# A change to a kernel

A Trainium2 kernel in Tile. Each change is traced through the code before it is run; then its result is given, and at the end why.

## The inputs

From the reference program:

~~~python
D_MODEL = 2048
BATCH = 1
SEQ = 256
DEPTH = 1
M_HEADS = 8
M_QK_DIM = 128
M_V_DIM = 256
M_CHUNK = 64
CONV_K = 4
M_QK = M_HEADS * M_QK_DIM
M_V = M_HEADS * M_V_DIM
D_HEADS = 8
D_QK_DIM = 128
D_V_DIM = 2 * D_QK_DIM
D_Q = D_HEADS * 2 * D_QK_DIM
D_V = D_HEADS * D_V_DIM
Q_BLOCK = 128
D_FF = -(-8 * D_MODEL // 768) * 256
EPS = 1e-6
IN_SIZES = (M_QK, M_QK, M_V, M_V, M_HEADS, M_HEADS, D_Q, D_Q, D_V, D_MODEL, D_MODEL)
N_IN = sum(IN_SIZES)
kernel_name = "hybrid_mlstm_diffattn_gated_block"
_drawn_inputs = setup_inputs
def setup_inputs(seed: int = 0) -> dict:
    key = jax.random.key(seed)
    ks = jax.random.split(key, 24)
    nrm = lambda k, shape, s: jax.random.normal(k, shape, jnp.float32) * s
    L = DEPTH
    f_bias = jnp.linspace(3.0, 6.0, M_HEADS, dtype=jnp.float32)[None, :] + nrm(ks[6], (L, M_HEADS), 0.1)
    return {
        "x": nrm(ks[0], (BATCH, SEQ, D_MODEL), 1.0),
        "attn_norm_w": 1.0 + nrm(ks[1], (L, D_MODEL), 0.02),
        "w_in": nrm(ks[2], (L, D_MODEL, N_IN), D_MODEL ** -0.5),
        "conv_w": nrm(ks[3], (L, CONV_K, 2 * M_QK), CONV_K ** -0.5),
        "conv_b": nrm(ks[4], (L, 2 * M_QK), 0.01),
        "b_igate": nrm(ks[5], (L, M_HEADS), 0.1),
        "b_fgate": f_bias,
        "mlstm_norm_w": 1.0 + nrm(ks[7], (L, M_V), 0.02),
        "lambda_q1": nrm(ks[8], (L, D_QK_DIM), 0.1),
        "lambda_k1": nrm(ks[9], (L, D_QK_DIM), 0.1),
        "lambda_q2": nrm(ks[10], (L, D_QK_DIM), 0.1),
        "lambda_k2": nrm(ks[11], (L, D_QK_DIM), 0.1),
        "diff_norm_w": 1.0 + nrm(ks[12], (L, D_V), 0.02),
        "w_branch_m": nrm(ks[13], (L, M_V, D_MODEL), M_V ** -0.5),
        "w_branch_d": nrm(ks[14], (L, D_V, D_MODEL), D_V ** -0.5),
        "w_out": nrm(ks[15], (L, D_MODEL, D_MODEL), D_MODEL ** -0.5),
        "ffn_norm_w": 1.0 + nrm(ks[16], (L, D_MODEL), 0.02),
        "w_ffn_gate": nrm(ks[17], (L, D_MODEL, D_FF), D_MODEL ** -0.5),
        "w_ffn_up": nrm(ks[18], (L, D_MODEL, D_FF), D_MODEL ** -0.5),
        "w_ffn_down": nrm(ks[19], (L, D_FF, D_MODEL), D_FF ** -0.5),
        "final_norm_w": 1.0 + nrm(ks[20], (D_MODEL,), 0.02),
    }
def setup_inputs(seed=0):
    import zlib
    import numpy as np
    out = dict(_drawn_inputs(seed))
    spreads = {}
    factors = {'attn_norm_w': 2.947,
     'conv_b': 62.071,
     'b_igate': 200.0,
     'mlstm_norm_w': 81.374,
     'lambda_k1': 2.859,
     'diff_norm_w': 64.996,
     'ffn_norm_w': 12.69,
     'final_norm_w': 23.781}
    for name, (base, spread) in spreads.items():
        noise = np.random.default_rng([zlib.crc32(name.encode()), seed]).standard_normal(out[name].shape)
        drawn = base * np.exp(spread * noise) if base else spread * noise
        out[name] = __import__('jax').numpy.asarray(drawn.astype(out[name].dtype))
    for name, factor in factors.items():
        out[name] = (out[name] * factor).astype(out[name].dtype)
    return out
~~~

## The kernel

This version passes the check below. Parts that the changes do not touch are left out, as marked.

~~~python
# ... lines 1 to 4 stand in the diff
from concourse._compat import with_exitstack
from concourse.masks import make_identity
F32 = mybir.dt.float32
F32R = mybir.dt.float32r
I32 = mybir.dt.int32
AF = mybir.ActivationFunctionType
ALU = mybir.AluOpType
AX = mybir.AxisListType
P = 128
S = 256
TT = S // P
D = 2048
NK = D // P
NH = 8
DK = 128
DV = 256
DFF = 5632
CONV_K = 4
EPS = 1e-6
LAM_INIT = 0.8 - 0.6 * math.exp(-0.3 * 0)
NEG = -1.0e30
OFF_MQ, OFF_MK, OFF_MV, OFF_MO = 0, 1024, 2048, 4096
# ... lines 27 to 36 stand in the diff
)
N_WARM = (6, 2)
TURN = {"q0", "k0", "hm1", "hm2", "hm3", "dq", "dk", "hd3", "y", "x1", "x1last", "g", "glast4"}
@with_exitstack
def hybrid_block(ctx, tc, x, attn_norm_w, w_in, conv_w, conv_b, b_igate, b_fgate, mlstm_norm_w,
                 lambda_q1, lambda_k1, lambda_q2, lambda_k2, diff_norm_w, w_branch_m, w_branch_d,
                 w_out, ffn_norm_w, w_ffn_gate, w_ffn_up, w_ffn_down, final_norm_w, out):
    nc = tc.nc
    PS = bass.MemoryType.PSUM
    traced0 = len(nc.cur_bb.bb.instructions)
    cp = ctx.enter_context(tc.tile_pool(name="cp", bufs=1))
    wp = ctx.enter_context(tc.tile_pool(name="wp", bufs=5))
    c4p = ctx.enter_context(tc.tile_pool(name="c4p", bufs=N_C4))
# ... lines 50 to 69 stand in the diff
            return t
# ... lines 71 to 76 stand in the diff
            for t in list(self.active):
                if t[0] > 0:
                    t[0] -= 1
                    continue
                try:
                    t[0] = next(t[1]) or 0
                except StopIteration:
                    t[2] = True
                    self.active.remove(t)
                    for q in self.lanes.values():
                        if q and q[0] is t:
                            q.pop(0)
        def until(self, cond, what=""):
            while not cond():
# ... lines 91 to 102 stand in the diff
    def three(o, a, b, first, last):
        nc.tensor.matmul(o, lhsT=a[0], rhs=b[0], start=first, stop=False)
        nc.tensor.matmul(o, lhsT=a[0], rhs=b[1], start=False, stop=False)
# ... lines 106 to 112 stand in the diff
        if scale_col is None:
            h = hi[:, 2 * pr:2 * pr + 2]
            nc.scalar.copy(out=h, in_=ps)
            nc.vector.tensor_tensor(out=lo[:, 2 * pr:2 * pr + 2], in0=ps, in1=h.bitcast(F32),
                                    op=ALU.subtract)
        else:
            for j in range(2):
                k = 2 * pr + j
                nc.scalar.activation(out=hi[:, k], in_=ps[:, j], func=AF.Identity, scale=scale_col(4 * g + k))
            for j in range(2):
                k = 2 * pr + j
                nc.vector.scalar_tensor_tensor(out=lo[:, k], in0=ps[:, j], scalar=scale_col(4 * g + k),
                                               in1=hi[:, k].bitcast(F32), op0=ALU.mult, op1=ALU.subtract)
    def across_task(kind, tile, dst, g, scale_col=None, rate=2):
        if kind in TURN:
            yield from turn_task(tile, dst, g, scale_col, rate)
        else:
            yield from transpose_task(lambda tt, j: tile[:, tt, j * P:(j + 1) * P], dst, g, scale_col)
    def transpose_task(src, dst, g, scale_col=None):
        yield 2
        dst.alloc(g)
        transpose_half(src, dst, g, 0, scale_col)
        yield 2
        transpose_half(src, dst, g, 1, scale_col)
        dst.ready[g] = True
# ... lines 138 to 144 left out
                yield
    def turn_task(src, dst, g, scale_col=None, rate=2):
        yield 1
        y = c4([P, 4, 4, TT, 32], "turned")
        for tt in range(TT):
            nc.vector.transpose(out=y[:, :, :, tt].rearrange("p b k s -> p k b s"),
                                in_=src[:, tt].rearrange("p (k b f) -> p k b f", k=4, f=32))
# ... lines 152 to 162 stand in the diff
            def i(k, n):
                return t[:, :, TT * k:TT * (k + n)].rearrange("p a u s -> p u a s")
            def o(x, k, n):
                return x[:, k:k + n].rearrange("p k (t a s) -> p (k t) a s", t=TT, s=32)
            if scale_col is None:
                nc.scalar.copy(out=o(hi, k, 2), in_=i(k, 2))
                nc.vector.tensor_tensor(out=o(lo, k, 2), in0=i(k, 2), in1=o(hi, k, 2).bitcast(F32), op=ALU.subtract)
            else:
                for j in (k, k + 1):
                    nc.scalar.activation(out=o(z, j, 1), in_=i(j, 1), func=AF.Identity, scale=scale_col(4 * g + j))
                nc.scalar.copy(out=hi[:, k:k + 2], in_=z[:, k:k + 2])
                nc.vector.tensor_tensor(out=lo[:, k:k + 2], in0=z[:, k:k + 2], in1=hi[:, k:k + 2].bitcast(F32),
# ... lines 175 to 180 stand in the diff
        def __init__(self, xt, w, c0, kts, name, done, first_kt=0):
            self.xt, self.done, self.name, self.k0, self.c0, self.kts = xt, done, name, first_kt, c0, kts
# ... lines 183 to 193 stand in the diff
                for j in range(0, len(g), 2):
                    self.units.append((p, len(self.groups) - 1, j))
            p.units = list(range(p.unit0, len(self.units)))
        def load(self, hook=None):
# ... lines 198 to 213 stand in the diff
                if p.by_token:
                    hi, lo = c4([P, 2, 512], "wht", F32R), c4([P, 2, 512], "wlt", F32R)
                else:
                    hi = wp.tile([P, 2, 512], F32R, tag="wh", name=f"wh_{p.name}")
                    lo = wp.tile([P, 2, 512], F32R, tag="wl", name=f"wl_{p.name}")
                self.parts[self.nsplit] = (hi, lo)
            hi, lo = self.parts[self.nsplit]
            r = self.raw[gi][:, j + i:j + i + step]
            nc.scalar.copy(out=hi[:, i:i + step], in_=r)
            nc.vector.tensor_tensor(out=lo[:, i:i + step], in0=r, in1=hi[:, i:i + step].bitcast(F32),
                                    op=ALU.subtract)
            self.part += step
            if self.part == 2:
                self.part = 0
                self.nsplit += 1
                if j == 2:
                    del self.raw[gi]
                    self.load()
        def split_to(self, u):
            while self.nsplit <= min(u, len(self.units) - 1):
# ... lines 234 to 240 stand in the diff
            for u in p.units:
                _, gi, j = feed.units[u]
                kts = feed.groups[gi][1][j:j + 2]
                if p.ahead:
                    feed.split_to(u + p.ahead)
                for i, kt in enumerate(kts):
                    if kt in p.hooks:
                        p.hooks[kt]()
                    hi, lo = feed.parts[u]
                    g = (kt - p.k0) // 4
                    side.until(lambda: p.xt.ready[g], p.name)
                    b = (hi[:, i], lo[:, i])
                    if p is first and kt == 0:
                        for n, (xi, wi) in enumerate(((0, 0), (1, 0), (0, 1))):
                            for tt in tts:
                                nc.tensor.matmul(acc[tt], lhsT=p.xt.get(0, tt)[xi], rhs=b[wi], start=n == 0, stop=False)
                    else:
                        for tt in tts:
                            three(acc[tt], p.xt.get(kt - p.k0, tt), b, kt == p.kts[0], kt == p.kts[-1])
                    side.tick()
            if p.by_token:
                p.done(acc, tts[0])
        if not p.by_token:
            p.done(acc)
    def rsqrt(v, n, name):
# ... lines 266 to 271 left out
        nc.vector.tensor_scalar(out=y.bitcast(I32), in0=iv, scalar1=-1.0, scalar2=1597463007.0,
                                op0=ALU.mult, op1=ALU.add)
        for i in range(3):
# ... lines 275 to 281 left out
            nc.vector.scalar_tensor_tensor(out=y2, in0=t, scalar=1.5, in1=y, op0=ALU.add, op1=ALU.mult)
            y = y2
        return y
    def mean_sq(ss, n, parts, name):
        v = small([P, n], f"ms_{name}")
        nc.vector.tensor_reduce(out=v, in_=ss, axis=AX.X, op=ALU.add)
        v2 = small([P, n], f"ms2_{name}")
        nc.vector.tensor_scalar(out=v2, in0=v, scalar1=1.0 / parts, scalar2=EPS,
                                op0=ALU.mult, op1=ALU.add)
        return v2
    def square_sum(src, acc):
        junk = t2([P, 512], "junk")
        nc.scalar.activation(out=junk[:, 0:src.shape[-1]], in_=src, func=AF.Square, accum_out=acc)
    allk = list(range(NK))
    XT = Split(4, "xt")
# ... lines 297 to 300 left out
    def load_x(c, i, n):
        m = 512 // n
        t = c4([P, TT, m], f"x{c}")
        nc.sync.dma_start(out=t, in_=x_v[c][:, :, i * m:(i + 1) * m])
        xs.setdefault(c, []).append(t)
# ... lines 306 to 309 left out
    nwa = c4([80, P], "nwa")
    nwb = c4([64, P], "nwb")
    rows = lambda v: v.rearrange("(r c) -> r c", c=P)
    nc.scalar.dma_start(out=nwa[0:16, :], in_=rows(attn_norm_w[0]))
    wz = c4([P, P], "wz")
# ... lines 315 to 317 left out
    warm = small([P, 1], "warm", bufs=1)
    nc.scalar.activation(out=warm, in_=ident[:, 0:1], func=AF.Square)
    mask_st = cp.tile([P, S], F32, name="mask_st")
# ... lines 321 to 329 left out
    attn_col = lambda kt: nw[:, kt:kt + 1]
    ffn_col = lambda kt: nw[:, 16 + kt:17 + kt]
    mn_col = lambda kt: nw[:, 32 + kt:33 + kt]
    dn_col = lambda kt: nw[:, 48 + kt:49 + kt]
    cb_col = lambda ft: nw[:, 64 + ft:65 + ft]
    cw_col = lambda j, ft: cw[:, j * 16 + ft:j * 16 + ft + 1]
    ssx = small([P, TT, 8], "ssx", bufs=1)
    nc.vector.memset(ssx, 0.0)
    def warm_up(n):
        wps = accp.tile([P, 512], F32, tag="acc", name="ps_warm")
        for _ in range(n):
            nc.tensor.matmul(wps[:, 0:P], lhsT=wz, rhs=wz, start=True, stop=True)
    def xt_half(c, pr, step):
        if pr == 0:
            XT.alloc(c)
        for k in (2 * pr, 2 * pr + 1):
            ps = trp.tile([P, 512], F32, tag="tr", name="ps_x") if k % 2 == 0 else at()
            for tt in range(TT):
                nc.tensor.transpose(ps[:, tt * P:(tt + 1) * P], x_cols(c, k)[:, tt], ident)
            hi, sc = XT.hi[c][:, k], attn_col(4 * c + k)
# ... lines 350 to 354 left out
        XT.ready[c] = True
    def x_squares(c):
        for tt in range(TT):
# ... lines 358 to 360 left out
        def f():
            c, j = kt // 4, kt % 4
            if kt < 2:
                xt_half(0, kt, 1)
                if kt == 0:
                    warm_up(N_WARM[1])
            if c < 3 and j >= 2:
                xt_half(c + 1, j - 2, 2)
            if j == 1 and c > 0:
                x_squares(c - 1)
            if kt == 14:
                feed.split_to(first.unit0 + 8)
                x_squares(3)
                rs1.append(rsqrt(mean_sq(ssx, TT, D, "x"), TT, "x"))
                feed.split_to(first.unit0 + 9)
        return f
    params = []
    def param_task():
# ... lines 379 to 383 left out
        ps = trp.tile([P, 512], F32, tag="tr", name="ps_nw")
# ... lines 385 to 391 left out
        for tt in range(TT):
# ... lines 393 to 395 left out
        for tt in range(TT):
# ... lines 397 to 401 left out
        for tt in range(TT):
# ... lines 403 to 405 left out
    def gates_load():
        raw = c4([P, NK, 16], "wg_raw")
# ... lines 408 to 412 left out
    def gates_task():
        raw, bg = wg_raw
# ... lines 415 to 431 left out
        ps = at()
        for tt in range(TT):
# ... lines 434 to 437 left out
        ps = at()
        for kt in allk:
# ... lines 440 to 482 left out
    def conv_task(tok, ft0, dst):
# ... lines 484 to 487 left out
        if dst.name in TURN:
            t = c4([P, 4, S], "turned")
            yield from turn(tok, t)
        for pr in range(2):
            y = t2([P, 2, S], "cv")
            if dst.name in TURN:
                ps = t[:, 2 * pr:2 * pr + 2]
            else:
                ps = trp.tile([P, 2, S], F32, tag="tr", name="ps_cv")
# ... lines 497 to 519 left out
        dst.ready[0] = True
# ... lines 521 to 544 left out
        nc.scalar.copy(out=ph, in_=pt)
# ... lines 546 to 548 left out
        for tt in range(TT):
# ... lines 550 to 554 left out
        for tt, o in enumerate(os):
            nc.vector.tensor_scalar(out=dn[:, tt, 0:1], in0=o[:, DV:DV + 1], scalar1=-1.0, scalar2=None, op0=ALU.mult)
        for tt, o in enumerate(os):
# ... lines 558 to 560 left out
        for tt, o in enumerate(os):
# ... lines 562 to 564 left out
        for tt in range(TT):
# ... lines 566 to 582 left out
        while not (all(t[2] for t in ts) and g in so):
# ... lines 584 to 587 left out
        for tt in range(TT):
# ... lines 589 to 598 left out
    def conv_done(side_name, half):
        def f(acc):
            tok = tokens_of(acc, "cv")
            dst = Split(1, f"{side_name}{half}")
            qk[side_name] = dst
            side.push("conv", conv_task(tok, (0 if side_name == "q" else 8) + 4 * half, dst))
        return f
    def mv_done(g):
        def f(acc):
            hi = vap.tile([P, TT, 2, DV + 2], F32R, tag="va", name="vah")
            lo = vap.tile([P, TT, 2, DV + 2], F32R, tag="va", name="val")
            values_of(acc, hi, lo)
            for tt in range(TT):
                nc.gpsimd.tensor_copy(out=hi[:, tt, :, DV:DV + 2], in_=one0[:, 0])
                nc.gpsimd.tensor_copy(out=lo[:, tt, :, DV:DV + 2], in_=one0[:, 1])
            side.push("groups", mlstm_group(g, qk["q"], qk["k"], (hi, lo)))
        return f
    def mo_done(g):
        def f(acc):
            t = c4([P, TT, 512], "so")
            sigmoid_of(acc, t)
            so[g] = t
# ... lines 621 to 623 left out
        def f(acc):
            t = c4([P, TT, 512], name)
            sigmoid_of(acc, t)
            dst.append(t)
        return f
    def bm_done(c):
        def f(acc):
            for tt in range(TT):
                nc.vector.tensor_tensor(out=ys[c][:, tt], in0=acc[tt], in1=ys[c][:, tt], op=ALU.mult)
        return f
    nlam = cp.tile([P, 1], F32, name="nlam")
    def lambda_task():
        lamt = c4([P, 4, DK], "lamt")
        for i, l in enumerate((lambda_q1, lambda_k1, lambda_q2, lambda_k2)):
            nc.sync.dma_start(out=lamt[:, i], in_=l[0].partition_broadcast(P))
        yield 8
        lsum = small([P, 2], "lsum", bufs=1)
        for i in range(2):
            nc.vector.tensor_tensor(out=lamt[:, 2 * i], in0=lamt[:, 2 * i], in1=lamt[:, 2 * i + 1], op=ALU.mult)
            nc.vector.tensor_reduce(out=lsum[:, i:i + 1], in_=lamt[:, 2 * i], axis=AX.X, op=ALU.add)
        yield 1
        lexp = small([P, 2], "lexp", bufs=1)
        nc.scalar.activation(out=lexp, in_=lsum, func=AF.Exp)
        yield 1
        nc.vector.scalar_tensor_tensor(out=nlam, in0=lexp[:, 1:2], scalar=-LAM_INIT, in1=lexp[:, 0:1],
                                       op0=ALU.add, op1=ALU.subtract)
    SCL = DK ** -0.5
    hdT = Split(4, "hdT")
    def diff_head(j, q, k, dv, hd, ssq):
        prs, zss = [], []
        for tt in range(TT):
            n = P * (tt + 1)
            sc = atp.tile([P, 2, S], F32, tag="at", name="ps_at")
            pr = t2([P, 2, S], "pr")
            mx = small([P, 2], "mx")
            for c in range(2):
                three(sc[:, c, 0:n], parts_of(q, 2 * j + c, slice(tt * P, (tt + 1) * P)),
                      parts_of(k, 2 * j + c, slice(0, n)), True, True)
            if tt:
                nc.scalar.copy(out=pr[:, :, 0:P], in_=sc[:, :, 0:P])
            for c in range(2):
                nc.vector.tensor_tensor(out=pr[:, c, n - P:n], in0=sc[:, c, n - P:n], in1=mask_ts, op=ALU.add)
# ... lines 666 to 669 left out
            for c in range(2):
                nc.scalar.activation(out=pr[:, c, 0:n], in_=pr[:, c, 0:n], func=AF.Exp, scale=SCL,
                                     bias=mx[:, c:c + 1], accum_out=zs[:, c:c + 1])
            prs.append(pr)
            zss.append(zs)
        yield 1
        for tt in range(TT):
# ... lines 677 to 683 left out
            nc.vector.scalar_tensor_tensor(out=pr[:, 0, 0:n], in0=pr[:, 0, 0:n], scalar=rz[:, 0:1],
                                           in1=pr[:, 1, 0:n], op0=ALU.mult, op1=ALU.add)
            yield
        yield 4
        psa = trp.tile([P, 512], F32, tag="tr", name="ps_aT")
        for tt in range(TT):
# ... lines 690 to 692 left out
        ah = t2([P, 384], "ah", F32R)
        al = t2([P, 384], "al", F32R)
        nc.scalar.copy(out=ah, in_=psa[:, 0:384])
        nc.vector.tensor_tensor(out=al, in0=psa[:, 0:384], in1=ah.bitcast(F32), op=ALU.subtract)
        del prs
        yield 4
        for tt in range(TT):
            o = at()
            for sb in range(tt + 1):
                c = (tt + sb) * P
                three(o[:, 0:DV], (ah[:, c:c + P], al[:, c:c + P]), (dv[0][:, sb, j], dv[1][:, sb, j]),
                      sb == 0, sb == tt)
            nc.scalar.copy(out=hd[:, tt, j], in_=o[:, 0:DV])
            yield 1
            square_sum(hd[:, tt, j], ssq[:, 2 * tt + j:2 * tt + j + 1])
    def diff_group(g, q, k, dv):
        while not (q.ready[0] and k.ready[0]):
            yield
        hd = c4([P, TT, 2, DV], "hd")
        ssq = small([P, 4], "ssq")
        ts = []
        for j in range(2):
            ts.append(side.spawn(diff_head(j, q, k, dv, hd, ssq)))
            yield 2
        while not all(t[2] for t in ts):
# ... lines 718 to 721 left out
        for tt in range(TT):
# ... lines 723 to 726 left out
        side.push("across", across_task(f"hd{g}", hd.rearrange("p t h d -> p t (h d)"), hdT, g, dn_col))
    def feat_done(side_name):
        def f(acc):
            tok = tokens_of(acc, "dqk")
            dst = Split(1, f"d{side_name}")
            qk[side_name] = dst
            side.push("conv", across_task("d" + side_name, tok, dst, 0, rate=2))
# ... lines 734 to 745 stand in the diff
    r2 = lambda tt: rs2[0][:, tt:tt + 1]
    def bd_done(c):
        def f(acc):
            s = sgd[c]
            for tt in range(TT):
                nc.vector.tensor_tensor(out=s[:, tt], in0=acc[tt], in1=s[:, tt], op=ALU.mult)
                nc.vector.tensor_tensor(out=s[:, tt], in0=ys[c][:, tt], in1=s[:, tt], op=ALU.add)
            ys[c] = None
            t = c4([P, TT, 512], f"x1_{c}")
            nc.sync.dma_start(out=t, in_=x_v[c])
            x1.append(t)
            side.push("tr", across_task("y" if c < 3 else "ylast", s, yT, c, None, 2 if c < 3 else 4))
        return f
    def wo_done(c):
        def f(acc):
            t = x1[c]
            for tt in range(TT):
                nc.vector.tensor_tensor(out=t[:, tt], in0=acc[tt], in1=t[:, tt], op=ALU.add)
            side.push("tr", across_task("x1" if c < 3 else "x1last", t, x1T, c, ffn_col, 2 if c < 3 else 4))
            side.push("sq", wo_squares(c))
        return f
    def wo_squares(c):
        yield 4
        for tt in range(TT):
            square_sum(x1[c][:, tt], ss1[:, tt, c:c + 1])
            yield
        if c == 3:
# ... lines 773 to 794 stand in the diff
        for i in range(2):
            t = c4([P, 2, 512], f"fw{i}")
            nc.sync.dma_start(out=t.rearrange("p a b -> p (a b)"),
                              in_=final_norm_w[1024 * i:1024 * (i + 1)].partition_broadcast(P))
            fw.append(t)
    def fd_done(c, last):
        def f(acc):
            for tt in range(TT):
                nc.vector.tensor_tensor(out=x1[c][:, tt], in0=acc[tt], in1=x1[c][:, tt], op=ALU.add)
# ... lines 804 to 809 stand in the diff
        yield 1
        for tt in range(TT):
            square_sum(x1[c][:, tt], ss2[:, tt, c:c + 1])
            yield
            weigh(c, tt)
            yield
        if c == 2:
            for tt in range(TT):
                s = small([P, 1], f"s3_{tt}", bufs=1)
                nc.vector.tensor_reduce(out=s, in_=ss2[:, tt, 0:3], axis=AX.X, op=ALU.add)
                nc.vector.tensor_scalar(out=s, in0=s, scalar1=1.0 / D, scalar2=EPS, op0=ALU.mult, op1=ALU.add)
                s3.append(s)
    s3 = []
    def final_done(acc, tt):
        t = x1[3][:, tt]
        side.until(lambda: len(s3) == TT)
        nc.vector.tensor_tensor(out=t, in0=acc[tt], in1=t, op=ALU.add)
        sq = small([P, 1], f"sq_{tt}", bufs=1)
        square_sum(t, sq)
        sd, v, hv, r0, h, r = (small([P, 1], f"f{i}") for i in range(6))
        nc.scalar.activation(out=sd, in_=sq, func=AF.Sqrt, scale=1.0 / D, bias=s3[tt])
        nc.vector.tensor_scalar(out=v, in0=sq, scalar1=1.0 / D, scalar2=s3[tt], op0=ALU.mult, op1=ALU.add)
# ... lines 832 to 834 left out
        nc.vector.scalar_tensor_tensor(out=r, in0=h, scalar=1.5, in1=r0, op0=ALU.add, op1=ALU.mult)
        for c in range(4):
            o = x1[c][:, tt]
            if c == 3:
                nc.vector.scalar_tensor_tensor(out=o, in0=o, scalar=r, in1=fw[1][:, 1], op0=ALU.mult, op1=ALU.mult)
            elif c == 2:
                nc.scalar.activation(out=o, in_=o, func=AF.Identity, scale=r)
# ... lines 842 to 845 left out
    prods = []
    def add(xt, wt, c0, kts, name, done, first_kt=0):
        p = Product(xt, wt, c0, kts, name, done, first_kt)
        prods.append(p)
        return p
    def add_named(name):
        kind, i = name[:2], int(name[2:])
        if kind in ("mq", "mk"):
            return add(XT, w, (OFF_MQ if kind == "mq" else OFF_MK) + 512 * i, allk, name, conv_done(kind[1], i))
        if kind == "bm":
            return add(hmT, w_branch_m[0], 512 * i, allk, name, bm_done(i))
        if kind == "bd":
            return add(hdT, w_branch_d[0], 512 * i, allk, name, bd_done(i))
# ... lines 859 to 862 left out
        }[kind]
        return add(XT, w, off + 512 * i, allk, name, done)
    for name in ORDER.split():
        add_named(name)
    first = prods[0]
    first.ahead, first.steps = 0, {0: 1, 4: 2, 8: 2}
    first.hooks = {kt: start_hook(kt) for kt in allk}
# ... lines 870 to 883 stand in the diff
    warm_up(N_WARM[0])
    for c in range(2):
        load_x(c, 0, 2)
        feed.load(lambda j: load_x(c, 1, 2) if j == 2 else None)
    load_x(2, 0, 1)
    feed.load()
    load_x(3, 0, 1)
    ps = trp.tile([P, 512], F32, tag="tr", name="ps_nwa")
    nc.tensor.transpose(ps[:, 0:16], nwa[0:16, :], ident[0:16, 0:16])
    nc.vector.tensor_copy(out=nw[:, 0:16], in_=ps[:, 0:16])
    one0 = cp.tile([P, 2, 2, 2], F32, name="one0")
    nc.gpsimd.memset(one0[:, 0], 1.0)
    nc.gpsimd.memset(one0[:, 1], 0.0)
    for p in prods:
        if p is first:
            side.push("param", param_task())
        if p.name == "mk0":
            gates_load()
# ... lines 902 to 908 stand in the diff
    for i in nc.cur_bb.bb.instructions[traced0:]:
        before = last_on.get(i.engine)
        if before is not None:
            tc.add_manual_dep(i, before.name,
                              mybir.DependencyInfo(mybir.DependencyClass.NoSync, mybir.DependencyReason.DATA),
                              reason="program order")
        last_on[i.engine] = i
_INS = ['x', 'attn_norm_w', 'w_in', 'conv_w', 'conv_b', 'b_igate', 'b_fgate', 'mlstm_norm_w',
        'lambda_q1', 'lambda_k1', 'lambda_q2', 'lambda_k2', 'diff_norm_w', 'w_branch_m', 'w_branch_d',
        'w_out', 'ffn_norm_w', 'w_ffn_gate', 'w_ffn_up', 'w_ffn_down', 'final_norm_w']
_OUTS = [((1, 256, 2048), 'float32')]
def kernel(**inputs):
    import numpy as _np
    import concourse.bacc as _bacc
    import concourse.tile as _tile
    from concourse import mybir as _mybir
    from concourse.bass_utils import run_bass_kernel_spmd as _run
    nc = _bacc.Bacc("TRN2", target_bir_lowering=False, num_devices=1)
    arrays, args = {}, []
    for name in _INS:
        a = _np.ascontiguousarray(inputs[name])
        arrays[f"in_{name}_dram"] = a
        args.append(nc.dram_tensor(f"in_{name}_dram", a.shape, _mybir.dt.from_np(a.dtype), kind="ExternalInput").ap())
    for i, (shape, dtype) in enumerate(_OUTS):
        dt = _mybir.dt.from_np(_np.dtype(dtype))
        args.append(nc.dram_tensor(f"out_{i}_dram", shape, dt, kind="ExternalOutput").ap())
# ... lines 935 to 937 left out
    got = tuple(r.results[0][f"out_{i}_dram"] for i in range(len(_OUTS)))
    return got[0]
~~~

## The check

Each version is built for the chip and then run in the instruction-level simulator with its race detector on. The run must end, and the outputs must be finite and agree with the reference within bounds. A version can fail by a data race, a semaphore race, a deadlock, NaN or inf, wrong values, a read of memory that it has not written, or a refusal by the build. The simulator fills memory that was never written with NaN and refuses most reads of bytes that still belong to an earlier tile. Tile gives a tile its slot at its first write; tiles of one tag take their slots in the order in which the code first writes them, while other ready work may be reordered; a deadlock over slots is found when the kernel is built.

## Change 1, to the kernel above

~~~diff
--- before.py
+++ after.py
@@ -1,4 +1,5 @@
 import math
+from contextlib import ExitStack
 import concourse.bass as bass
 import concourse.tile as tile
 from concourse import mybir
@@ -27,10 +28,11 @@
 OFF_MI = 6144
 OFF_DQ, OFF_DK, OFF_DV = 6160, 8208, 10256
 OFF_GM, OFF_GD = 12304, 14352
-N_C4 = 25
+N_C4 = 23
 N_T2 = 9
+N_RAW = 4
 AHEAD = 4
-TURN_WAIT = 6
+TURN_OUT, TURN_BACK = 4, 4
 ORDER = (
     "mq0 mk0 mo0 mo1 mv0 mv1 mq1 mk1 mo2 mo3 mv2 mv3 gm0 gm1 gm2 gm3 bm0 bm1 bm2 bm3 "
     "dq0 dk0 dv0 dq1 dk1 dv1 dq2 dk2 dv2 dq3 dk3 dv3 gd0 gd1 gd2 gd3 bd0 bd1 bd2 bd3"
@@ -50,20 +52,32 @@
     vap = ctx.enter_context(tc.tile_pool(name="vap", bufs=4))
     smp = ctx.enter_context(tc.tile_pool(name="smp", bufs=4))
     drp = ctx.enter_context(tc.tile_pool(name="drp", bufs=3, space=bass.MemoryType.DRAM))
-    accp = ctx.enter_context(tc.tile_pool(name="accp", bufs=4, space=PS))
-    trp = ctx.enter_context(tc.tile_pool(name="trp", bufs=2, space=PS))
-    atp = ctx.enter_context(tc.tile_pool(name="atp", bufs=2, space=PS))
+    banks = ExitStack()
+    ctx.enter_context(banks)
+    accp = banks.enter_context(tc.tile_pool(name="accp", bufs=4, space=PS))
+    trp = banks.enter_context(tc.tile_pool(name="trp", bufs=2, space=PS))
+    atp = banks.enter_context(tc.tile_pool(name="atp", bufs=2, space=PS))
+    late = []
     def c4(shape, name, dt=F32):
         return c4p.tile(shape, dt, tag="c4", name=name)
+    def c4v(shape, name, dt=F32):
+        return vap.tile(shape, dt, tag="va", name=name)
     def small(shape, name, dt=F32, bufs=4):
         return smp.tile(shape, dt, tag=name, name=name, bufs=bufs)
     def t2(shape, name, dt=F32):
         return smp.tile(shape, dt, tag="t2", name=name, bufs=N_T2)
     def at():
         return atp.tile([P, 512], F32, tag="at", name="ps_at")
+    def bank(name):
+        if late:
+            return late[0].tile([P, 512], F32, tag="bank", name=name)
+        return accp.tile([P, 512], F32, tag="acc", name=name)
+    def feed_forward_banks():
+        banks.close()
+        late.append(ctx.enter_context(tc.tile_pool(name="bankp", bufs=8, space=PS)))
     class Side:
         def __init__(self):
-            self.active, self.lanes = [], {}
+            self.active, self.lanes, self.n = [], {}, 0
         def spawn(self, gen):
             t = [0, gen, False]
             self.active.append(t)
@@ -71,6 +85,7 @@
         def push(self, lane, gen):
             self.lanes.setdefault(lane, []).append(gen)
         def tick(self):
+            self.n += 1
             for q in self.lanes.values():
                 if q and (not isinstance(q[0], list)):
                     q[0] = self.spawn(q[0])
@@ -91,12 +106,31 @@
                 self.tick()
     side = Side()
     class Split:
-        def __init__(self, n4, name):
+        def __init__(self, n4, name, sums=()):
             self.hi, self.lo, self.ready, self.name = [None] * n4, [None] * n4, [False] * n4, name
+            self.sums, self.shi, self.slo, self.get_tile = sums, {}, {}, c4
         def alloc(self, g):
-            self.hi[g] = c4([P, 4, S], f"{self.name}h{g}", F32R)
-            self.lo[g] = c4([P, 4, S], f"{self.name}l{g}", F32R)
+            self.hi[g] = self.get_tile([P, 4, S], f"{self.name}h{g}", F32R)
+            self.lo[g] = self.get_tile([P, 4, S], f"{self.name}l{g}", F32R)
             return self.hi[g], self.lo[g]
+        def add_up(self, g, block):
+            z = c4([P, 4, 2, P], "sums")
+            out = [z[:, i] if len(block(0, 0).shape) == 3 else z[:, i].rearrange("p j (a s) -> p j a s", s=32)
+                   for i in range(4)]
+            a11, a12, a21, a22 = (block(t, h) for t in range(2) for h in range(2))
+            for o, x, y, op in ((out[0], a12, a22, ALU.add), (out[1], a21, a22, ALU.subtract),
+                                (out[2], out[0], a21, ALU.subtract), (out[3], a11, out[2], ALU.subtract)):
+                nc.vector.tensor_tensor(out=o, in0=x, in1=y, op=op)
+            self.shi[g] = c4([P, 4, 2, P], f"{self.name}sh{g}", F32R)
+            self.slo[g] = c4([P, 4, 2, P], f"{self.name}sl{g}", F32R)
+            nc.scalar.copy(out=self.shi[g], in_=z)
+            nc.vector.tensor_tensor(out=self.slo[g], in0=z, in1=self.shi[g].bitcast(F32), op=ALU.subtract)
+        def quarter(self, g, what, j):
+            if what in ("a", "b", "c", "d"):
+                i = "abcd".index(what)
+                return self.shi[g][:, i, j], self.slo[g][:, i, j]
+            t, h = what
+            return self.get(4 * g + 2 * h + j, t)
         def get(self, kt, tt):
             sl = slice(tt * P, (tt + 1) * P)
             return self.hi[kt // 4][:, kt % 4, sl], self.lo[kt // 4][:, kt % 4, sl]
@@ -106,7 +140,10 @@
         nc.tensor.matmul(o, lhsT=a[1], rhs=b[0], start=False, stop=last)
     def transpose_half(src, dst, g, pr, scale_col=None):
         hi, lo = dst.hi[g], dst.lo[g]
-        ps = trp.tile([P, 2, S], F32, tag="tr", name="ps_tr")
+        if late:
+            ps = late[0].tile([P, 2, S], F32, tag="bank", name="ps_tr")
+        else:
+            ps = trp.tile([P, 2, S], F32, tag="tr", name="ps_tr")
         for j in range(2):
             for tt in range(TT):
                 nc.tensor.transpose(ps[:, j, tt * P:(tt + 1) * P], src(tt, 2 * pr + j), ident)
@@ -152,11 +189,13 @@
             yield
         d = drp.tile([4, 32, 4, 256], F32, tag="d", name="across")
         nc.gpsimd.dma_start(out=d.rearrange("a f b n -> (a f) (b n)"), in_=y.rearrange("p b k t s -> p (b k t s)"))
+        del y
+        yield TURN_OUT
         t = c4([P, 4, 4 * TT, 32], "across")
         for b in range(4):
             nc.gpsimd.dma_start(out=t[32 * b:32 * b + 32].rearrange("p a u s -> p a (u s)"),
                                 in_=d[:, :, b].rearrange("a f n -> f a n"))
-        yield TURN_WAIT
+        yield TURN_BACK
         hi, lo = dst.alloc(g)
         z = None if scale_col is None else c4([P, 4, S], "scaled")
         for k in range(0, 4, 2):
@@ -175,6 +214,12 @@
                                         op=ALU.subtract)
             if k == 0:
                 yield
+        if g in dst.sums:
+            yield
+            if z is None:
+                dst.add_up(g, lambda tt, h: t[:, :, 4 * h:4 * h + 4].rearrange("p a (j t) s -> p t j a s", t=TT)[:, tt])
+            else:
+                dst.add_up(g, lambda tt, h: z[:, 2 * h:2 * h + 2, tt * P:(tt + 1) * P])
         yield
         dst.ready[g] = True
     class Product:
@@ -183,11 +228,115 @@
             self.w = w.rearrange("(kt p) n -> p kt n", p=P)
             self.groups = [kts[i:i + 4] for i in range(0, len(kts), 4)]
             self.hooks, self.ahead, self.by_token, self.steps = {}, AHEAD, False, {}
+    SEVEN = (("P3", (0, 1), None, (0, 1)), ("P1", (0, 0), None, (0, 0)), ("P2", (1, 0), None, "d"),
+             ("P4", (1, 0), (1, 1), "a"), ("P5", (1, 1), (0, 1), "b"), ("P6", (0, 1), (1, 0), "c"),
+             ("P7", (0, 0), (0, 1), (1, 0)))
+    class Op:
+        def __init__(self, pair, chunk, raw, half, add, uses, frees):
+            self.pair, self.chunk, self.raw, self.half, self.add = pair, chunk, raw, half, add
+            self.uses, self.frees, self.added, self.parts = uses, frees, False, None
+        def sum_up(self):
+            if self.add and not self.added:
+                o, x = (feed.raw[g][:, 2 * h:2 * h + 2] for g, h in ((self.raw, self.half), self.add))
+                nc.vector.tensor_tensor(out=o, in0=o, in1=x, op=ALU.add)
+            self.added = True
+        def split(self):
+            self.sum_up()
+            r = feed.raw[self.raw][:, 2 * self.half:2 * self.half + 2]
+            hi = wp.tile([P, 2, 512], F32R, tag="wh", name=f"wh_{self.pair.name}")
+            lo = wp.tile([P, 2, 512], F32R, tag="wl", name=f"wl_{self.pair.name}")
+            nc.scalar.copy(out=hi, in_=r)
+            nxt = feed.units[feed.nsplit + 1:feed.nsplit + 2]
+            if nxt and isinstance(nxt[0], Op):
+                nxt[0].sum_up()
+            nc.vector.tensor_tensor(out=lo, in0=r, in1=hi.bitcast(F32), op=ALU.subtract)
+            self.parts = hi, lo
+            for g in self.frees:
+                del feed.raw[g]
+                feed.load()
+    class Pair:
+        def __init__(self, xt, wa, ca, wb, cb, chunks, sums, name, post, first_chunk=0):
+            self.xt, self.chunks, self.sums, self.name, self.post, self.g0 = xt, chunks, sums, name, post, first_chunk
+            self.cols = [(w.rearrange("(kt p) n -> p kt n", p=P), c) for w, c in ((wa, ca), (wb, cb))]
+            self.banks, self.finished, self.ahead = {}, {}, AHEAD
+        def plan(self, feed):
+            keys, sevens, plain = {}, [], []
+            for ch in self.chunks:
+                if ch in self.sums:
+                    for i, (bank_, (blk, h), add, x) in enumerate(SEVEN):
+                        frees = [(ch, 1)] if i == 5 else [(ch, 0)] if i == 6 else []
+                        sevens.append((ch, (ch, blk), h, add and ((ch, add[0]), add[1]), [(bank_, x)], frees))
+                else:
+                    for blk in range(2):
+                        for h in range(2):
+                            uses = [((("P1", "P7"), ("P2", "P8"))[blk][t], (t, h)) for t in range(TT)]
+                            plain.append((ch, (ch, blk), h, None, uses, [(ch, blk)] if h else []))
+            order = []
+            while sevens or plain:
+                order += [sevens.pop(0)] if sevens else []
+                order += [plain.pop(0)] if plain else []
+            self.ops = []
+            for ch, raw, h, add, uses, frees in order:
+                if raw not in keys:
+                    keys[raw] = len(feed.groups)
+                    feed.groups.append((self, raw))
+                self.ops.append(Op(self, ch, keys[raw], h, add and (keys[add[0]], add[1]), uses,
+                                   [keys[f] for f in frees]))
+            feed.units += self.ops
+            names = [b for op in self.ops for b, _ in op.uses]
+            self.left = {b: 2 * names.count(b) for b in names}
+        def source(self, raw):
+            ch, blk = raw
+            w_, c = self.cols[blk]
+            return w_[:, 4 * ch:4 * ch + 4, c:c + 512]
+        def run(self):
+            side.push("post", self.post(self))
+            u0 = feed.units.index(self.ops[0])
+            for n, op in enumerate(self.ops):
+                feed.split_to(u0 + n + self.ahead)
+                g = op.chunk - self.g0
+                side.until(lambda: self.xt.ready[g], self.name)
+                hi, lo = op.parts
+                for j in range(2):
+                    for b, x in op.uses:
+                        first = b not in self.banks
+                        if first:
+                            self.banks[b] = bank(f"acc_{self.name}_{b}")
+                        self.left[b] -= 1
+                        three(self.banks[b], self.xt.quarter(g, x, j), (hi[:, j], lo[:, j]), first, self.left[b] == 0)
+                        if self.left[b] == 0:
+                            self.finished[b] = side.n
+                    if len(op.uses) == 2 or j == 1:
+                        side.tick()
+        def after(self, b, ticks):
+            while b not in self.finished or side.n < self.finished[b] + ticks:
+                yield
+    def quarters(pair):
+        def op(o, i0, i1, op_):
+            nc.vector.tensor_tensor(out=o, in0=i0, in1=i1, op=op_)
+        ps = pair.banks
+        yield from pair.after("P3", 2)
+        s3, u, v, x = (t2([P, 512], f"q{i}") for i in range(4))
+        nc.scalar.copy(out=s3, in_=ps["P3"])
+        yield from pair.after("P6", 2)
+        op(u, s3, ps["P6"], ALU.subtract)
+        op(v, u, ps["P4"], ALU.add)
+        yield
+        op(x, v, ps["P5"], ALU.subtract)
+        op(u, ps["P5"], u, ALU.subtract)
+        for t, c, b, o, op_ in ((0, 0, "P1", s3, ALU.add), (1, 0, "P7", v, ALU.subtract),
+                                (0, 1, "P2", u, ALU.add), (1, 1, "P8", x, ALU.add)):
+            yield from pair.after(b, 2)
+            op(o, ps[b], o, op_)
+            yield t, c, o
     class Feed:
         def __init__(self):
             self.groups, self.units, self.nload, self.nsplit = [], [], 0, 0
             self.raw, self.parts, self.part = {}, {}, 0
         def add(self, p):
+            if isinstance(p, Pair):
+                p.plan(self)
+                return
             p.unit0 = len(self.units)
             for g in p.groups:
                 self.groups.append((p, g))
@@ -198,16 +347,23 @@
             if self.nload == len(self.groups):
                 return
             p, g = self.groups[self.nload]
-            raw = wp.tile([P, 4, 512], F32, tag="wr", name=f"wr_{p.name}", bufs=3)
-            step = p.steps.get(g[0], 4)
-            for j in range(0, 4, step):
-                if hook is not None:
-                    hook(j)
-                nc.sync.dma_start(out=raw[:, j:j + step],
-                                  in_=p.w[:, g[0] + j:g[0] + j + step, p.c0:p.c0 + 512])
+            raw = wp.tile([P, 4, 512], F32, tag="wr", name=f"wr_{p.name}", bufs=N_RAW)
+            if isinstance(p, Pair):
+                nc.sync.dma_start(out=raw, in_=p.source(g))
+            else:
+                step = p.steps.get(g[0], 4)
+                for j in range(0, 4, step):
+                    if hook is not None:
+                        hook(j)
+                    nc.sync.dma_start(out=raw[:, j:j + step],
+                                      in_=p.w[:, g[0] + j:g[0] + j + step, p.c0:p.c0 + 512])
             self.raw[self.nload] = raw
             self.nload += 1
         def split(self, step=2):
+            if isinstance(self.units[self.nsplit], Op):
+                self.units[self.nsplit].split()
+                self.nsplit += 1
+                return
             p, gi, j = self.units[self.nsplit]
             i = self.part
             if i == 0:
@@ -234,7 +390,10 @@
                 self.split()
     feed = Feed()
     def run(p):
-        acc = [accp.tile([P, 512], F32, tag="acc", name=f"acc_{p.name}_{tt}") for tt in range(TT)]
+        if isinstance(p, Pair):
+            p.run()
+            return
+        acc = [bank(f"acc_{p.name}_{tt}") for tt in range(TT)]
         if p.by_token:
             p.start()
         for tts in ([(0,), (1,)] if p.by_token else [(0, 1)]):
@@ -734,12 +893,12 @@
         return f
     def dv_done(g):
         def f(acc):
-            hi, lo = c4([P, TT, 2, DV], "dvh", F32R), c4([P, TT, 2, DV], "dvl", F32R)
+            hi, lo = c4v([P, TT, 2, DV], "dvh", F32R), c4v([P, TT, 2, DV], "dvl", F32R)
             values_of(acc, hi, lo)
             side.push("groups", diff_group(g, qk["q"], qk["k"], (hi, lo)))
         return f
     yT = Split(4, "yT")
-    x1T = Split(4, "x1T")
+    x1T = Split(4, "x1T", {0})
     x1 = []
     rs2 = []
     ss1 = small([P, TT, 4], "ss1", bufs=1)
@@ -773,22 +932,21 @@
             yield 1
             rs2.append(rsqrt(mean_sq(ss1, TT, D, "x1"), TT, "x1"))
     parts = [(0, 4), (4, 8), (8, 11)]
-    gs = {}
-    def fg_done(f_):
-        def f(acc):
+    def gate_up_post(gT, i):
+        def task(pair):
             g = c4([P, TT, 512], "g")
-            for tt in range(TT):
-                nc.scalar.activation(out=g[:, tt], in_=acc[tt], func=AF.Silu, scale=r2(tt))
-            gs[f_] = g
-        return f
-    def fu_done(f_, gT, i):
-        def f(acc):
-            g = gs.pop(f_)
-            for tt in range(TT):
-                nc.vector.scalar_tensor_tensor(out=g[:, tt], in0=acc[tt], scalar=r2(tt), in1=g[:, tt],
-                                               op0=ALU.mult, op1=ALU.mult)
-            side.push("tr", across_task("g" if i < len(gT.hi) - 1 else f"glast{len(gT.hi)}", g, gT, i, None, 2 if i < len(gT.hi) - 1 else 4))
-        return f
+            for got in quarters(pair):
+                if got is None:
+                    yield
+                    continue
+                t, c, q = got
+                if c == 0:
+                    nc.scalar.activation(out=g[:, t], in_=q, func=AF.Silu, scale=r2(t))
+                else:
+                    nc.vector.scalar_tensor_tensor(out=g[:, t], in0=q, scalar=r2(t), in1=g[:, t],
+                                                   op0=ALU.mult, op1=ALU.mult)
+            side.push("tr", across_task("g", g, gT, i))
+        return task
     ss2 = small([P, TT, 4], "ss2", bufs=1)
     fw = []
     def load_fw():
@@ -804,6 +962,18 @@
             if last:
                 side.push("fin", final_squares(c))
         return f
+    def down_post(c, last):
+        def task(pair):
+            for got in quarters(pair):
+                if got is None:
+                    yield
+                    continue
+                t, j, q = got
+                nc.vector.tensor_tensor(out=x1[c + j][:, t], in0=x1[c + j][:, t], in1=q, op=ALU.add)
+            if last:
+                for j in range(2):
+                    side.push("fin", final_squares(c + j))
+        return task
     def weigh(c, tt):
         nc.vector.tensor_tensor(out=x1[c][:, tt], in0=x1[c][:, tt], in1=fw[c // 2][:, c % 2], op=ALU.mult)
     def final_squares(c):
@@ -870,14 +1040,17 @@
     for c in range(4):
         add(yT, w_out[0], 512 * c, allk, f"wo{c}", wo_done(c))
     for pi, (f0, f1) in enumerate(parts):
-        gT = Split(f1 - f0, f"gT{pi}")
-        lastp = pi == len(parts) - 1
+        gT = Split(f1 - f0, f"gT{pi}", {0})
+        gT.get_tile = lambda shape, name, dt: (c4v if int(name[-1]) >= 2 else c4)(shape, name, dt)
+        last = pi == len(parts) - 1
         for f_ in range(f0, f1):
-            add(x1T, w_ffn_gate[0], 512 * f_, allk, f"fg{f_}", fg_done(f_))
-            add(x1T, w_ffn_up[0], 512 * f_, allk, f"fu{f_}", fu_done(f_, gT, f_ - f0))
-        for c in range(4):
-            p = add(gT, w_ffn_down[0], 512 * c, list(range(4 * f0, 4 * f1)), f"fd{pi}{c}",
-                    fd_done(c, lastp), 4 * f0)
+            prods.append(Pair(x1T, w_ffn_gate[0], 512 * f_, w_ffn_up[0], 512 * f_, list(range(4)), {0}, f"fgu{f_}",
+                              gate_up_post(gT, f_ - f0)))
+        for c in (0,) if last else (0, 2):
+            prods.append(Pair(gT, w_ffn_down[0], 512 * c, w_ffn_down[0], 512 * (c + 1), list(range(f0, f1)), {f0},
+                              f"fd{pi}{c}", down_post(c, last), f0))
+        for c in (2, 3) if last else ():
+            p = add(gT, w_ffn_down[0], 512 * c, list(range(4 * f0, 4 * f1)), f"fd{pi}{c}", fd_done(c, last), 4 * f0)
     p.by_token, p.done, p.start = True, final_done, lambda: None
     for p in prods:
         feed.add(p)
@@ -902,7 +1075,9 @@
             side.push("conv", gates_task())
         if p.name == "bm0":
             side.push("param", lambda_task())
-        if p.name == "fg0":
+        if p.name == "fgu0":
+            feed_forward_banks()
+        if p.name == "fd20":
             load_fw()
         run(p)
     last_on = {}
~~~

### Trace

1. Hunks in order.
- Constants: `N_C4` 25→23, `N_RAW = 4`, and `TURN_WAIT` becomes `TURN_OUT, TURN_BACK`.
- Pools: the three PSUM pools go under `banks`; `bank()` and `feed_forward_banks()` open eight banks late; `c4v` uses tag "va".
- `Side.n` counts ticks. `Split` gains `sums`, `add_up`, `quarter`, `get_tile`.
- `transpose_half` picks a pool. `turn_task` gets two waits and the sums.
- `SEVEN`, `Op`, `Pair`, `quarters` are new. `Feed` and `run` dispatch on them.
- `dv_done` uses `c4v`; `x1T` and the `gT`s have sums {0}.
- Gate/up and most down products become Pairs, with new post tasks; the load of `fw` moves to "fd20".

2. Algebra. `add_up` gives a=A12+A22, b=A21−A22, c=a−A21, d=A11−c. In `SEVEN` the tuple (blk, h) is column block and K half, so P3=A12·B21, P1=A11·B11, P2=d·B12, P4=a(B12+B22), P5=b(B22+B21), P6=c·S with S=B12+B21+B22, P7=A21(B11+S).
`u = s3 - P6`, `v = u + P4` = A21·S − A22·B21. So P7−v = A21·B11+A22·B21. `x = v - P5` = A21·B12+A22·B22, a complete C22. `u = P5 - u` plus P2 gives A11·B12+A12·B22. P1+s3 is C11. All four quarters are right. The plain chunks send (blk,t) to P1, P7, P2, P8, the same four outputs, and P8 always exists because every Pair has plain chunks.

3. Do in-place weight sums destroy a block still needed? Gate/up order, 19 ops: sevens at 0,2,4,6,8,10,12 with plain ops between. B12 is split for P2 at op 4; `nxt[0].sum_up()` inside op 5's split then turns it into B12+B22. P5's sum (op 7's split) reads B21 before P6's sum (op 9's split) changes it. P7's sum (op 11's split) reads the changed B21, as wanted. The sum of the next op lies between the current op's hi and lo; could it change the current `r`? The neighbour of every seven is a plain op on another chunk, because there are 12 or, for three chunks, 8 plain ops against 7. Closed.

4. Raw buffers. The printed start calls `feed.load` three times and each free loads one, so three are outstanding. Keys: 0=(0,0) at op 0, 1=(1,0) at op 1, 2=(0,1) at op 4, 3=(1,1) at op 5, 4 at op 9, 5 at op 13, 6 at op 15, 7 at op 17. Frees: op 3→loads 3; op 7→4; op 10→5; op 11→6; op 12→7; ops 14, 16, 18→the next pair's 0, 1, 2. Every key is loaded before use. P6's addend, key 2, is freed after op 10's split; P7's addend is in key 0, freed at op 12. The three-chunk pair: frees at 3, 7, 10, 11, 12, 14 against uses at 5, 9, 13; also in time. Four slots hold this.

5. Split slots: "wh" and "wl" have 5 slots, ahead is 4. Splitting op n+4 waits for op n−1's matmuls. Can a new pair's op 0 wait for a bank whose last reader on VectorE is queued behind that split? A pair takes eight banks. P6 ends at op 10; two ticks later, around op 11, P6 and P4 are read, and P5 one tick on; P3 was copied at the start. So four banks are free inside the pair. P1 and P7 end at op 16 and are read during op 17. P2 and P8 end at op 18 and are read at the next pair's first ticks. The new pair needs one bank at op 0, two at op 1, one at op 4. No cycle. The tasks lie in the sequential lane "post", so two pairs' `quarters` do not hold t2 tiles together: 4 of 9.

6. Accumulation flags. `first = b not in self.banks` sets start only on a bank's first matmul; `left` is 2 per use, and stop falls on the last. Each accumulator has its own bank, which the Trainium skill's PSUM page requires of groups that are open at once on the same quadrants and each begin with a start, since a first matmul clears the bits of the whole bank there. Reads follow `finished`, and Tile orders engines on a bank.

7. Pool exchange. 4+2+2 banks close and 8 open; reverse order is kept by the ExitStack, and no PSUM pool is entered between. Who could still use `accp`, `trp` or `atp`? At "fgu0", diff and mlstm tasks have finished, since bd and wo required their products; `ylast` was needed by wo. `x1last` and "g" are in `TURN` and go through DRAM without PSUM. `bank` and `transpose_half` test `late`. wo3's `done` was emitted before. Whether the builder accepts closing a pool mid-trace is not printed; the LIFO order favours it.

8. Layouts of the sums. In `turn_task`, u is (k t) with t fastest, as `o` shows. `t[:, :, 4h:4h+4]` covers k=2h, 2h+1; "(j t)" then selects tt. Result [P,2,4,32], three free dims, like the existing `i(k, 2)`. The output z[:, i] as [P,2,4,32] matches. For x1T, `z` is [P,4,S] with ranges [P,2,P], rank 3, taking the other branch. `ready` is set after the sums, so `quarter` never reads unwritten `shi`. Only g=0 is in sums and `g = op.chunk - self.g0` gives 0 for chunk f0.

9. Operands. `op(u, s3, ps["P6"])` and the rest have at most one PSUM input, as the PSUM page requires. GpSimd touches no PSUM. Silu reads SBUF `q`. Matmul operands are F32R: [P,128] and [P,512].

10. c4 with 23 slots. During wo3: yT 8, x1 4, x1T groups 0 to 2 with sums 8 = 20, plus `t` and "scaled" = 22. Gate phase: x1T 10, x1 4, gT groups 0 and 1 with sums 6 = 20, plus g, turned, across = 23. Does the last fit leave a cycle? A waiting tile only waits for a turn or a PE use already queued; the `g` tile is freed by the transpose into "turned". At fd20, two `fw` loads may wait for x1T, freed by fgu10's matmuls, whose raws are already queued earlier on sync. At the end: x1 4, fw 2, gT 4, twelve "wht"/"wlt" = 22; `shi` was last read in fd20.

11. "va" has 4 slots of 4128 bytes (1032 fp32); the new tiles take 4096. dv2 needs group 0 finished: three products, 48 ticks, lie between dv0 and dv2. The turns cost about 20 ticks and a diff head about 20, so group 0's value reads are emitted before dv2's write, although parts of these tasks are left out. gT groups 2 and 3 need four slots; gT1's follow the down products of gT0.
Space: c4 falls 2×4 KiB and raw rises 8 KiB: net zero.

12. Ends. fd20's post finishes within a few ticks of fd22, pushes `final_squares` 0 and 1 before fd22's done pushes 2 in the same lane, so `s3` sums three written columns. `fw` is loaded at fd20, before `weigh`. `p` after the loop is fd23, a Product. `rs2` is filled well before op 17 of fgu0. Names `fg_done`, `gs`, `lastp` have no printed user left.

13. Weighing. No fault was found. Riskiest is the reuse of the eight banks across pairs, closed by the early reads of P3 to P6 in `quarters`; next are the tight c4 count and the mid-kernel pool exchange. Rounding from one seven-product chunk per product is small with hi/lo parts. The forecast is a pass.

Verdict before the run: it passes the check (chance of passing: 77 in 100).

### Result

The version passed the check. It also gave the right result on a Trainium2 chip.

## Why change 1 passed

A near version deadlocked:

~~~text
DeadlockException: Deadlock detected!
Tile dvh_6361 (needed by I-6363, InstActivation from kernel.py::557) is waiting for a slot of tag 'c4' of pool 'c4p' (bufs=23); all of that tag's slots are held by across_6303, dkh0_6357, dkl0_6358, dqh0_6170, dql0_6171, hdTh0_4978, hdTh1_5621, hdTh2_6264, hdTl0_4979, hdTl1_5622, hdTl2_6265, xth0_148, xth1_199, xth2_263, xth3_332, xtl0_149, xtl1_200, xtl2_264, xtl3_333, y0_2824, y1_3049, y2_3244, y3_3406.
Tile wr_gd1_6470 (needed by I-6471, InstDMACopy from kernel.py::358) is waiting for a slot of tag 'wr' of pool 'wp' (bufs=4); all of that tag's slots are held by wr_gd0_6250, wr_gd0_6295, wr_gd1_6343, wr_gd1_6393.
[cut]
~~~

From that version to this one:

~~~diff
--- before.py
+++ after.py
@@ -894,5 +894,5 @@
     def dv_done(g):
         def f(acc):
-            hi, lo = c4([P, TT, 2, DV], "dvh", F32R), c4([P, TT, 2, DV], "dvl", F32R)
+            hi, lo = c4v([P, TT, 2, DV], "dvh", F32R), c4v([P, TT, 2, DV], "dvl", F32R)
             values_of(acc, hi, lo)
             side.push("groups", diff_group(g, qk["q"], qk["k"], (hi, lo)))
~~~

In the near version the tightest `c4` point is the fourth attention group, not the feed-forward. The near version's message lists 23 holders: eight `xt`, four `y`, six `hdT`, four `dq`/`dk`, and one `across`. `dvh` is the 24th tile and `dvl` would be the 25th. The old `N_C4 = 25` would have held exactly that set; with 23 there is no slot.

None of them can be freed first. `xt` is still read by the `gd` products, `y` and `hdT` by the `bd` products, and `dq`/`dk` by the `diff_group` that `dv_done` pushes after its writes. `across` is likely kept by the second half of the turn, after `if k == 0: yield`. The final loop's "program order" dependencies put this later work behind the waiting InstActivation I-6363.

The rule, from the code and message: when all of its tag's slots are held, a tile whose first write precedes, in an engine's fixed order, the work that would free any of them never gets one. Here `c4v` moves both value tiles to the four "va" slots, idle once the mlstm groups are done, which hold two groups. The fourth group then waits only for the second group's reads, traced well before. The only differing line is this one. The `wr_gd1_6470` wait is likely a consequence.

The trace in hindsight. Step 11 decided it: it found the "va" slots enough for `dvh` and `dvl`. It never asked what they would have cost in `c4`, and step 10 began its count at wo3, missing the 23 tiles already live at the last dv product.

Step 11 is false in "three products, 48 ticks, lie between dv0 and dv2": after dv0's done come dq1, dk1, dv1, dq2, dk2 and dv2 itself before dv2's write, six products of 16 ticks, 96. The margin is larger than claimed. Its tick costs rest partly on left-out lines. The pass settles step 7's doubt about closing the PSUM pools and step 10's tight count, for this build.

To carry over. When a change lowers a shared tag's slot count, count the tag's live tiles at every phase, including phases whose code hardly changes. Check that each new tile's first write does not precede, in the engines' fixed order, the work that frees its slot.
